# A change to a kernel

A Trainium2 kernel in Tile. Each change is traced through the code before it is run; then its result is given, and at the end why.

## The inputs

From the reference program:

~~~python
D_MODEL = 1024
BATCH = 1
SEQ = 512
DEPTH = 2
EPS_RMS = 1e-6
EPS_LN = 1e-5
W_CONV = D_MODEL
CONV_K = 31
W_POOL = D_MODEL
POOL_WINDOWS = (2, 4, 8, 16)
POOL_GROUPS = len(POOL_WINDOWS)
POOL_GW = W_POOL // POOL_GROUPS
W_EVEN_IN = 3 * W_CONV + 2 * W_POOL
W_EVEN_MIX = W_CONV + W_POOL
LRU_HEADS = 12
LRU_HD = 128
W_LRU = LRU_HEADS * LRU_HD
LRU_CONV_K = 4
LRU_C = 8.0
N_EVEN = (DEPTH + 1) // 2
N_ODD = DEPTH // 2
N_A_LAYERS = DEPTH // 2
N_B_LAYERS = DEPTH - N_A_LAYERS
SSM_GROUP = 16
SSM_GROUPS = D_MODEL // SSM_GROUP
SSM_STATE = 64
SSM_CHUNK = 128
DT_MIN = 1e-3
DT_MAX = 1e-1
HEAD_DIM = 64
N_HEADS = D_MODEL // HEAD_DIM
N_KV_HEADS = N_HEADS // 4
GQA_GROUP = N_HEADS // N_KV_HEADS
WINDOW = 128
ATTN_BLOCK = 128
ROPE_THETA = 500000.0
ROT_DIM = HEAD_DIM // 4
D_FF = 4 * D_MODEL
PLE_DIM = 256
RMS_EPS = 1e-6
NEG_INF = -1e30
_drawn_inputs = setup_inputs
def setup_inputs(seed=0):
    out = dict(first_inputs(seed))
    for name, value in second_inputs(seed + 1).items():
        if name != "x":
            out[name + "_2"] = value
    return out
def setup_inputs(seed=0):
    import zlib
    import numpy as np
    out = dict(_drawn_inputs(seed))
    spreads = {}
    factors = {'norm_even': 4.147,
     'conv_a_b': 8.0,
     'ln_a_g': 8.0,
     'ln_a_b': 8.0,
     'pool_b': 8.0,
     'norm_odd': 6.184,
     'b_rg': 8.0,
     'b_ig': 8.0,
     'norm_mix_2': 6.611,
     'ssm_lambda_re_2': 64.0,
     'ssm_log_dt_2': 2.714,
     'ssm_b_re_2': 3.684,
     'ssm_b_im_2': 3.704,
     'ssm_c_re_2': 3.753,
     'ssm_c_im_2': 3.718,
     'kv_norm_2': 8.0,
     'attn_sinks_2': 24.665,
     'norm_ple_2': 8.0,
     'norm_final_2': 7.99}
    for name, (base, spread) in spreads.items():
        noise = np.random.default_rng([zlib.crc32(name.encode()), seed]).standard_normal(out[name].shape)
        drawn = base * np.exp(spread * noise) if base else spread * noise
        out[name] = __import__('jax').numpy.asarray(drawn.astype(out[name].dtype))
    for name, factor in factors.items():
        out[name] = (out[name] * factor).astype(out[name].dtype)
    return out
~~~

## The kernel

This version passes the check below. Parts that the changes do not touch are left out, as marked.

~~~python
from contextlib import ExitStack, contextmanager, nullcontext
import numpy as np
import concourse.bass as bass
import concourse.tile as tile
from concourse import mybir
F32 = mybir.dt.float32
F32R = mybir.dt.float32r
I32 = mybir.dt.int32
BF16 = mybir.dt.bfloat16
AF = mybir.ActivationFunctionType
ALU = mybir.AluOpType
PSUM = bass.MemoryType.PSUM
T = 512
D = 1024
KC = 31
def pack_w(w):
    k, n = w.shape
    return np.ascontiguousarray(w.reshape(k // 128, 128, n // 128, 128).transpose(2, 1, 0, 3)).reshape(n // 128, 128, k)
def group_w(w):
    n, p, k = w.shape
    c = 1024 // k
    return np.ascontiguousarray(w.reshape(n // c, c, p, k).transpose(0, 2, 1, 3)).reshape(n // c, p, 1024)
def cols(v):
    return np.ascontiguousarray(v.reshape(-1, 128).T)
class Vecs:
    def __init__(self):
        self.parts, self.at, self.n = [], {}, 0
    def add(self, name, a):
        self.at[name] = (self.n, a.shape[1])
        self.parts.append(a)
        self.n += a.shape[1]
    def array(self):
        return np.ascontiguousarray(np.concatenate(self.parts, axis=1))
PF = np.arange(1024).reshape(8, 8, 16).transpose(0, 2, 1).reshape(-1)
PT = np.arange(512).reshape(64, 8).T.reshape(-1)
QH = np.array([[(2 * kp) * 4 + i, (2 * kp + 1) * 4 + i] for kp in range(2) for i in range(4)]).reshape(-1)
QP = (QH[:, None] * 64 + np.arange(64)[None]).reshape(-1)
def gcols(v):
    return cols(v[PF])
def pair_n(a):
    r = a.reshape((32, 2, 64) + a.shape[2:])
    r = np.moveaxis(r, 0, 2)
    return np.ascontiguousarray(r).reshape((128, 32) + a.shape[2:])
def host_layout(i):
    f = {}
    f["xT"] = np.ascontiguousarray(i["x"][0].T[PF]).reshape(8, 128, T)
    f["w_in_even"] = pack_w(i["w_in_even"][0][PF])
    f["pool_w"] = group_w(np.stack([pack_w(i["pool_w"][0, g]) for g in range(4)]).reshape(8, 128, 256))
    f["w_out_even"] = pack_w(i["w_out_even"][0][:, PF])
    f["w_in_odd"] = pack_w(i["w_in_odd"][0][PF])
    f["w_rig"] = np.stack([i["w_rg"][0], i["w_ig"][0]], axis=2).reshape(12, 128, 256)
    f["w_out_odd"] = pack_w(i["w_out_odd"][0][:, PF])
    f["pT"] = np.stack([i["p_2"][0, 0][PT].T.reshape(2, 128, T), i["p_2"][1, 0].T.reshape(2, 128, T)])
    f["w_proj"] = np.stack([group_w(pack_w(i["w_ple_proj_2"][l][:, PF])) for l in range(2)])
    f["w_gate"] = np.stack([pack_w(i["w_ple_gate_2"][l][PF][:, PF]) for l in range(2)])
    f["w_up"] = np.stack([pack_w(i["w_up_2"][l][PF]) for l in range(2)])
    f["w_down"] = np.stack([pack_w(i["w_down_2"][l][:, PF]) for l in range(2)])
    g = i["ssm_w_glu_2"][0][PF]
    f["w_glu"] = pack_w(np.concatenate([g[:, :1024][:, PF], g[:, 1024:][:, PF]], axis=1))
    f["w_k"] = pack_w(i["w_k_2"][PF])
    f["w_v"] = np.ascontiguousarray(i["w_v_2"][PF].reshape(2, 4, 128, 256).transpose(0, 2, 1, 3)).reshape(2, 128, 1024)
    f["w_q"] = pack_w(i["w_q_2"][0][PF][:, QP])
    f["w_o"] = np.stack([group_w(pack_w(i["w_o_2"][0][QP[:512]][:, PF])), group_w(pack_w(i["w_o_2"][0][QP[512:]][:, PF]))])
    b = lambda n: pair_n(i[n][0]).reshape(128, 8, 64).transpose(1, 0, 2)
    c = lambda n: pair_n(i[n][0].transpose(0, 2, 1)).reshape(128, 8, 64).transpose(1, 0, 2)
    g = lambda a: np.repeat(a.reshape(32, 2, 1, 16), 64, axis=2).reshape(8, 4, 128, 16).transpose(0, 2, 1, 3).reshape(8, 128, 64)
    f["bc"] = np.ascontiguousarray(np.concatenate([b("ssm_b_re_2"), b("ssm_b_im_2"), c("ssm_c_re_2"), c("ssm_c_im_2"),
                                                   g(i["final_norm"]), g(i["norm_mix_2"][0])], axis=2))
    v = Vecs()
    v.add("g_even", gcols(i["norm_even"][0]))
    v.add("conv_a_w", np.ascontiguousarray(i["conv_a_w"][0].reshape(KC, 8, 128).transpose(2, 1, 0)).reshape(128, 8 * KC))
    v.add("conv_a_b", cols(i["conv_a_b"][0]))
    v.add("ln_g", cols(i["ln_a_g"][0]))
    v.add("ln_b", cols(i["ln_a_b"][0]))
    v.add("pool_b", cols(i["pool_b"][0]))
    v.add("pool_scale", cols(i["pool_scale"][0]))
    v.add("g_odd", gcols(i["norm_odd"][0]))
    v.add("conv_c_w", np.ascontiguousarray(i["conv_c_w"][0].reshape(4, 12, 128).transpose(2, 1, 0)).reshape(128, 48))
    v.add("conv_c_b", cols(i["conv_c_b"][0]))
    v.add("b_rg", cols(i["b_rg"][0]))
    v.add("b_ig", cols(i["b_ig"][0]))
    v.add("lam", cols(i["lru_lambda"][0]))
    v.add("log_dt", np.repeat(i["ssm_log_dt_2"][0].reshape(32, 2).T, 64, axis=0))
    v.add("lam_re", pair_n(i["ssm_lambda_re_2"][0]))
    v.add("lam_im", pair_n(i["ssm_lambda_im_2"][0]))
    v.add("d", cols(i["ssm_d_2"][0]))
    v.add("g_fin1", gcols(i["final_norm"]))
    v.add("g_fin1_d", cols(i["final_norm"]))
    v.add("g_mix0_d", cols(i["norm_mix_2"][0]))
    for l in range(2):
        v.add(f"g_mix{l}", gcols(i["norm_mix_2"][l]))
# ... lines 92 to 94 left out
    v.add("g_fin2", gcols(i["norm_final_2"]))
    v.add("sinks", np.repeat(i["attn_sinks_2"][0][QH].reshape(1, 16), 128, axis=0))
    f["vecs"] = v.array()
    c = Vecs()
    c.add("ident", np.eye(128, dtype=np.float32))
    fix = np.zeros((128, 30), np.float32)
    o = 0
    for w in (2, 4, 8, 16):
        fix[:, o:o + w] = w / np.minimum(np.arange(1, w + 1), w).astype(np.float32)
        o += w
    c.add("fix", fix)
    c.add("eye16", np.tile(np.eye(16, dtype=np.float32), (8, 1)))
    c.add("chunk", np.repeat(np.arange(64, dtype=np.float32)[None], 128, axis=0))
    c.add("half", np.repeat(np.repeat(np.eye(2, dtype=np.float32)[::-1], 64, axis=0), 16, axis=1))
    c.add("not0", np.repeat((np.arange(64) > 0).astype(np.float32)[None], 128, axis=0))
    f["consts"] = c.array()
    inv = np.float32(500000.0) ** (-np.arange(0, 16, 2, dtype=np.float32) / np.float32(16))
    ang = np.arange(T, dtype=np.float32)[None, :] * inv[:, None].astype(np.float32)
    cs, sn = np.cos(ang, dtype=np.float32), np.sin(ang, dtype=np.float32)
    ct, st = np.ones((2, 64, T), np.float32), np.zeros((2, 64, T), np.float32)
    ct[:, 0:8], ct[:, 8:16], st[:, 0:8], st[:, 8:16] = cs, cs, -sn, sn
    f["rope"] = np.stack([ct.reshape(128, T), st.reshape(128, T)])
    qi = np.arange(128)[:, None] + 128
    kj = np.arange(256)[None, :]
    band = (kj <= qi) & (qi - kj < 128)
    mask = np.where(band, 0.0, -1e30).astype(np.float32)
    first = np.where(kj <= qi - 128, 0.0, -1e30).astype(np.float32)
    f["mask"] = np.concatenate([mask, first], axis=1)
    return f, v.at, c.at
class Kern:
    LOOK = 3
    X0, X1, WARM, EARLY, EAGER = 0, (0, 1), 24, 0, 2
    SMALLP, BN = 3000, 0
    NACT, CACT = range(8), range(0, 8, 2)
    LNC, LNS = (6, 3), (7, 2)
    YA, LNP, SQB, TS = 3, 2, 3, (8, 0, 0)
    SQX, EPOS = (0, 2, 5), (0, 4)
    BOOST = 400
    on_pool = frozenset(range(107))
    def __init__(self, ctx, tc, I, O, vat, cat):
        self.tc, self.nc, self.I, self.O = tc, tc.nc, I, O
        self.vat, self.cat = vat, cat
        P = lambda name, bufs, **k: ctx.enter_context(tc.tile_pool(name=name, bufs=bufs, **k))
        self.p_const = P("const", 1)
        self.p_raw = P("raw", 2)
        self.p_hi = P("whi", 3)
        self.p_lo = P("wlo", 3)
        self.p_h = P("h", 10)
        self.p_xg = P("xg", 16)
        self.p_s = P("small", 4)
        self.ps_st = P("stats", 1, space=PSUM)
        self.dram = P("dram", 1, space=bass.MemoryType.DRAM)
        self.chunks, self.prepped, self.next_prep, self.next_get = [], {}, 0, 0
    _uid = 0
    def uid(self):
        Kern._uid += 1
        return Kern._uid
    @contextmanager
    def phase(self, sq=("sq", 2), accs=1, **banks):
        u = self.uid()
        with self.tc.tile_pool(name=f"ps{u}", bufs=1, space=PSUM, reuse_waits="tile") as self.ps:
            with self.tc.tile_pool(name=f"l{u}", bufs=1, reuse_waits="tile") as self.p_l:
                self.banks, self.sq, self.accs = banks, sq, accs
                yield
    def H(self, name="h"):
        return self.p_h.tile([128, T], F32, tag="h", name=name)
    p_m = None
    def L(self, tag, bufs=1, dt=F32, shape=(128, T)):
        p = self.p_m if self.p_m and tag in ("acc", "sq", "rs") else self.p_l
        return p.tile(list(shape), dt, tag=tag, name=tag, bufs=bufs)
    def X(self):
        return [self.p_xg.tile([128, T], F32R, tag="xg", name="xg") for _ in range(2)]
    def LR(self, tag, bufs):
        return [self.L(tag, bufs, F32R) for _ in range(2)]
    def bank(self, tag="mm"):
        if tag == "st":
            return self.ps_st.tile([128, T], F32, tag="st", name="st")
        return self.ps.tile([128, T], F32, tag=tag, name=tag, bufs=self.banks[tag])
    def V(self, name, j=0, n=1):
        o, w = self.vat[name]
        return self.vecs[:, o + j:o + j + n]
    def act(self, out, in_, func, scale=1.0, bias=0.0):
        self.nc.scalar.activation(out=out, in_=in_, func=func, scale=scale, bias=bias)
    def tt(self, out, a, b, op, eng=None):
        (eng or self.nc.vector).tensor_tensor(out=out, in0=a, in1=b, op=op)
    def mul(self, out, a, b, eng=None):
        self.tt(out, a, b, ALU.mult, eng)
    def add(self, out, a, b, eng=None):
        self.tt(out, a, b, ALU.add, eng)
    def sub(self, out, a, b, eng=None):
        self.tt(out, a, b, ALU.subtract, eng)
    def stt(self, out, a, s, b, op0, op1):
        self.nc.vector.scalar_tensor_tensor(out=out, in0=a, scalar=s, in1=b, op0=op0, op1=op1)
    def ts(self, out, a, s1, op0, s2=None, op1=None, eng=None):
        (eng or self.nc.vector).tensor_scalar(out=out, in0=a, scalar1=s1, scalar2=s2, op0=op0, **({} if op1 is None else {"op1": op1}))
    def after(self, engine=mybir.EngineType.PE):
        return self.tc.issue_after([i for i in self.nc.cur_bb.bb.instructions if i.engine == engine][-1])
    def later(self, n):
        return self.tc.high_priority(offset=-n)
    def queue_w(self, ap, kt, tag=None):
        self.chunks.append((ap, kt, tag))
    def prep(self, n, tags=None):
# ... lines 197 to 201 left out
        with self.tc.high_priority(offset=self.BOOST if n > 3 else 0):
            raw = self.p_raw.tile([128, 1024], F32, tag="raw", name="raw")
            nc.sync.dma_start(out=raw[:, :w], in_=ap)
            hi = self.L(*tags[0], F32R, (128, m)) if tags else self.p_hi.tile([128, 1024], F32R, tag="hi", name="hi")
            self.act(hi[:, :w], raw[:, :w], AF.Copy)
            lo = self.L(*tags[1], F32R, (128, m)) if tags else self.p_lo.tile([128, 1024], F32R, tag="lo", name="lo")
            self.sub(lo[:, :w], raw[:, :w], hi.bitcast(F32)[:, :w], nc.gpsimd if n in self.on_pool else None)
        self.prepped[n] = (hi, lo)
    def get_w(self):
        n = self.next_get
        self.next_get += 1
        while self.next_prep <= min(n + self.LOOK, len(self.chunks) - 1, self.hold - 1):
            self.prep(self.next_prep)
            self.next_prep += 1
        return self.prepped.pop(n)
    def mm3(self, out, w, wk, x, start, stop):
        hi, lo = w
        xh, xl = x
        sl = slice(wk * 128, wk * 128 + 128)
        mm = self.nc.tensor.matmul
        mm(out, hi[:, sl], xh, start=start, stop=False)
        mm(out, hi[:, sl], xl, start=False, stop=False)
        mm(out, lo[:, sl], xh, start=False, stop=stop)
    def split(self, x, tiles, g=None):
        hi, lo = tiles
        if g is None:
            self.act(hi, x, AF.Copy)
            self.sub(lo, x, hi.bitcast(F32))
        else:
            self.act(hi, x, AF.Copy, scale=g)
            self.stt(lo, x, g, hi.bitcast(F32), ALU.mult, ALU.subtract)
        return hi, lo
    def mtile(self, xs, tag="mm", o=None):
        o = self.bank(tag) if o is None else o
        w = self.get_w()
        for k, x in enumerate(xs):
            self.mm3(o, w, k, x, k == 0, k == len(xs) - 1)
        return o
    def square_sum(self, hs, g=None, eng=None):
        acc = self.L("acc", self.accs)
        first = None
        for k, h in enumerate(hs):
            q = self.L(*self.sq)
            if eng:
                self.mul(q, h, h, eng)
            else:
                self.act(q, h, AF.Square, scale=1.0 if g is None else self.V(g, k))
            if k == 0:
                first = q
# ... lines 251 to 253 left out
    def sums(self, hs, w):
        n = w.shape[-1]
        st = self.bank("st")
        for k, h in enumerate(hs):
            q = self.p_xg.tile([128, T], F32, tag="xg", name="sq")
            self.act(q, h, AF.Square)
            for b in range(4):
                self.nc.tensor.matmul(st[:, b * n:b * n + n], q[:, b * 128:b * 128 + 128], w[:, k], start=k + b == 0, stop=k == 7 and b == 3)
        return st[:, 0:4 * n]
    def columns(self, acc, st, o):
        with self.tc.high_priority(offset=1500):
            for b in range(4):
                self.nc.tensor.matmul(st[:, o + b:o + b + 1], acc[:, b * 128:b * 128 + 128], self.ones[:, 0:1], start=True, stop=True)
    def rsqrt_col(self, v):
        w = v.shape[-1]
        s = self.p_s.tile([128, 16], F32, tag="rs", name="rs_s")
        y, e = s[:, 0:w], s[:, w:2 * w]
        with self.tc.high_priority(offset=1500):
            self.ts(y.bitcast(I32), v.bitcast(I32), -0.5, ALU.mult, float(0x5F3759DF), ALU.add)
            for _ in range(3):
                self.stt(e, y, -0.5, y, ALU.mult, ALU.mult)
                self.mul(e, e, v)
                self.stt(y, e, 1.5, y, ALU.add, ALU.mult)
        return y
    def rms_col(self, acc, eps=1e-6, tag="st"):
        st = self.bank(tag)
        self.columns(acc, st, 0)
        v = self.p_s.tile([128, 4], F32, tag="v", name="v_s")
        with self.tc.high_priority(offset=1500):
            self.ts(v, st[:, 0:4], 1.0 / D, ALU.mult, eps, ALU.add)
        return self.rsqrt_col(v)
    def spread_bank(self, d, tag="st"):
        with self.tc.high_priority(offset=1500):
            bc = self.bank(tag)
            for b in range(4):
                self.nc.tensor.matmul(bc[:, 128 * b:128 * b + 128], d[:, b:b + 1].to_broadcast([128, 128]), self.ident, start=True, stop=True)
        return bc
    def spread(self, d, bufs=1, tag="st"):
        out = self.L("rs", bufs)
        self.act(out, self.spread_bank(d, tag), AF.Copy)
        return out
    def rstd(self, hs, tag="st"):
        return self.spread(self.rms_col(self.square_sum(hs), tag=tag), tag=tag)
    def consts(self):
        nc = self.nc
        self.vecs = self.p_const.tile([128, self.I["vecs"].shape[1]], F32, name="vecs")
        nc.sync.dma_start(out=self.vecs, in_=self.I["vecs"])
        ct = self.p_const.tile([128, self.I["consts"].shape[1]], F32, name="ctile")
        nc.scalar.dma_start(out=ct, in_=self.I["consts"])
        C = lambda n: ct[:, self.cat[n][0]:self.cat[n][0] + self.cat[n][1]]
        self.ident, self.fix, self.eye16, self.chunk, self.not0 = (C(n) for n in ("ident", "fix", "eye16", "chunk", "not0"))
        self.half = C("half")
        self.halfpi = self.p_const.tile([128, 1], F32, name="halfpi")
        nc.gpsimd.memset(self.halfpi, 1.5707963267948966)
        self.ones = self.p_const.tile([128, 128], F32, name="ones")
        nc.vector.memset(self.ones, 1.0)
        o = self.bank("st")
        for _ in range(self.WARM):
            nc.tensor.matmul(o[:, 0:128], self.ones, self.ones, start=True, stop=True)
        warm = self.p_const.tile([128, 1], F32, name="warm")
        self.act(warm, self.halfpi, AF.Silu)
        self.tab, self.U, self.acc12 = [], [], []
    def load_x(self, ps=None):
        h = []
        for k in range(8):
            if ps is not None and k == self.X0:
                ps += self.proj_in(1, "big", 16)
            t = self.H("h")
            self.nc.sync.dma_start(out=t, in_=self.I["xT"][k])
            h.append(t)
            for _ in range(self.X1.count(k)):
                self.prep(self.next_prep)
                self.next_prep += 1
        return h
    def even(self, h, behind_norm, extra, tables):
        nc = self.nc
        hw = self.L("hw", 1, F32, (128, 8 * KC))
        self.ts(hw, self.V("conv_a_w", 0, 8 * KC), 0.5, ALU.mult)
        xu, acc = [], None
        for k in range(8):
            q = self.L("b", 9)
            if k in self.SQX:
                self.mul(q, h[k], h[k], nc.gpsimd)
            else:
                self.act(q, h[k], AF.Square)
            xu.append(self.split(h[k], self.LR("big", 16), self.V("g_even", k)))
            if k == 0:
                acc = q
# ... lines 342 to 344 left out
        first = [self.bank() for _ in range(4)]
        ws = [self.get_w() for _ in range(2)]
        for k in range(8):
            for o, w in zip(first, ws):
                self.mm3(o, w, k, xu[k], k == 0, k == 7)
        def more(i, ks):
            for k in ks:
                with self.after():
                    self.mm3(first[i], ws[i], k, xu[k], k == 0, k == 7)
        ws += [self.get_w() for _ in range(2)]
        more(2, range(self.EPOS[0]))
        st = self.bank("st")
        with self.after():
            self.columns(acc, st, 0)
        v = self.p_s.tile([128, 4], F32, tag="v", name="v_s")
        with self.tc.high_priority(offset=1500):
            self.ts(v, st[:, 0:4], 1.0 / D, ALU.mult, 1e-6, ALU.add)
        if self.BN == 0:
            behind_norm()
# ... lines 364 to 366 left out
        more(2, range(self.EPOS[0], self.EPOS[1]))
        with self.after():
            rb = self.spread_bank(rc)
        rs = self.L("rs")
        with self.tc.high_priority(offset=1500):
            self.act(rs, rb, AF.Copy)
        more(2, range(self.EPOS[1], 8))
        more(3, range(8))
        xg = []
        for k in range(8):
            n = self.L("pl", 3)
            self.stt(n, h[k], self.V("g_even", k), rs, ALU.mult, ALU.mult)
            xg.append(self.split(n, self.X()))
        us = []
        for c in range(8):
            th = self.L("th", 2)
            u = self.L("b", 9)
            if c < self.EAGER:
                pv, pg = first[2 * c:2 * c + 2]
                self.mul(th, pg, rs)
                pg = th
                self.mul(u, pv, rs)
                pv = u
            else:
                pv = self.mtile(xg)
                pg = self.mtile(xg)
            self.act(th, pg, AF.Tanh, scale=0.5)
            self.stt(u, th, 1.0, pv, ALU.add, ALU.mult)
            us.append(u)
            if c == self.EAGER - 1:
                if self.BN == 2:
                    behind_norm()
                extra()
        csum = None
        with self.later(4000):
            for c in range(0, 8, 2):
                cs = (c, c + 1)
                ps = [self.bank("cv") for _ in cs]
                for j in range(KC - 2, -1, -1):
                    s = KC - 1 - j
                    for q, y in zip(cs, ps):
                        w = hw[:, q * KC + j:q * KC + j + 1]
                        if s == 1:
                            self.act(y[:, 1:], us[q][:, :T - 1], AF.Identity, scale=w, bias=self.V("conv_a_b", q))
                            self.act(y[:, 0:1], self.ones[:, 0:1], AF.Copy, scale=self.V("conv_a_b", q))
                        else:
                            self.stt(y[:, s:], us[q][:, :T - s], w, y[:, s:], ALU.mult, ALU.add)
                for q, y in zip(cs, ps):
                    self.stt(us[q], us[q], hw[:, q * KC + KC - 1:q * KC + KC], y, ALU.mult, ALU.add)
                    if q == 1:
                        csum = self.L("b", 9)
                        self.add(csum, us[0], us[1])
                    elif q > 1:
                        self.add(csum, csum, us[q])
        conv = us
        yb, ds = [], {}
        def pooled(g):
            w = 2 << g
            ds[g] = []
            for c in range(2):
                pb = self.mtile(xg)
                v = self.L("v", 2)
                self.act(v, pb, AF.Copy)
                cur, sh = v, 1
                while sh < w:
                    n = self.L("pl", 3)
                    nc.scalar.copy(out=n[:, :sh], in_=cur[:, :sh])
                    self.add(n[:, sh:], cur[:, sh:], cur[:, :T - sh])
                    cur, sh = n, sh * 2
                o = w - 2
                self.mul(cur[:, :w], cur[:, :w], self.fix[:, o:o + w])
                self.stt(v, cur, 1.0 / w, v, ALU.mult, ALU.subtract)
                ds[g].append(self.split(v, self.LR("d", 6)))
        pooled(0)
        for g in range(4):
# ... lines 442 to 444 left out
            for c in range(2):
                pg = self.mtile(xg)
                sg = self.L("gt", 3)
                self.act(sg, pg, AF.Silu)
                gates.append(sg)
            if g % 2 == 0:
                pw = self.get_w()
            for c in range(2):
                op = self.bank()
                for k in range(2):
                    self.mm3(op, pw, (g % 2) * 4 + c * 2 + k, ds[g][k], k == 0, k == 1)
                t = gates[c]
                self.stt(t, op, self.V("pool_b", 2 * g + c), t, ALU.add, ALU.mult)
                yb.append(self.split(t, self.LR("big", 16), self.V("pool_scale", 2 * g + c)))
        mu = self.bank("st")
        nc.tensor.matmul(mu, self.ones, csum, start=True, stop=True)
        qs = []
        for c in range(9):
            if c < 8:
                with self.after(mybir.EngineType.DVE) if c else nullcontext():
                    self.stt(conv[c], mu, -1.0 / D, conv[c], ALU.mult, ALU.add)
                q = self.L("sq", self.SQB)
                self.act(q, conv[c], AF.Square)
                qs.append(q)
            if c == 2:
                acc = self.L("acc")
            if c > 1:
                with self.after(mybir.EngineType.DVE):
                    self.add(acc, acc if c > 2 else qs[0], qs[c - 1])
        for m in range(8):
            o = self.mtile(yb)
            self.add(h[m], o, h[m])
        ga, ya = [], []
        for c in range(8):
            pg, w = self.bank(), self.get_w()
            for k in range(8):
                if (c, k) == self.LNC:
                    with self.after():
                        rc = self.rms_col(acc, 1e-5)
                    tables(1)
                if (c, k) == self.LNS:
                    with self.after():
                        lrs = self.spread(rc)
                with self.after() if self.LNC <= (c, k) <= self.LNS else nullcontext():
                    self.mm3(pg, w, k, xg[k], k == 0, k == 7)
            g = self.L("big", 16)
            self.act(g, pg, AF.Silu)
            ga.append(g)
        def normed(c):
            self.mul(conv[c], conv[c], lrs)
            self.act(conv[c], conv[c], AF.Silu, scale=self.V("ln_g", c), bias=self.V("ln_b", c))
        def gated(c):
            self.mul(conv[c], conv[c], ga[c])
        def halved(c):
            ya.append(self.split(conv[c], self.LR("big", 16)))
        for c in range(10 + self.LNP):
            for f, k in ((normed, c), (gated, c - self.LNP), (halved, c - self.LNP - 1)):
                if 0 <= k < 8:
                    with self.after(mybir.EngineType.DVE) if c else nullcontext():
                        f(k)
        tables(2)
        n = self.YA
        ws, os = [self.get_w() for _ in range(n)], [self.bank() for _ in range(n)]
        for k in range(8):
            for o, w in zip(os, ws):
                self.mm3(o, w, k, ya[k], k == 0, k == 7)
        for m in range(8):
            o = os[m] if m < n else self.mtile(ya)
            self.add(h[m], o, h[m])
        return h
    def queue_even(self):
        I = self.I
# ... lines 517 to 531 left out
    G, LAG, XR = 2, 3, 2
    ODD_MS = (range(0, 7), range(7, 8))
    LRU = 300
    def queue_odd(self):
        I = self.I
        for n in range(-self.LAG, 12):
            if n + self.LAG < 12:
                self.queue_w(I["w_in_odd"][n + self.LAG], 8)
            if n >= 0:
                self.queue_w(I["w_rig"][n], 2, "wr")
                self.queue_w(I["w_in_odd"][12 + n], 8)
        for ms in self.ODD_MS:
            for q in range(2):
                for m in ms:
                    self.queue_w(I["w_out_odd"][m][:, 768 * q:768 * q + 768], 6)
    def odd(self, h):
        nc = self.nc
        xg = [self.split(h[k], self.X(), self.V("g_odd", k)) for k in range(8)]
        acc = self.square_sum(h)
        rs = None
        ysp = []
        heads = {}
        G = self.G
        for n in range(-self.LAG, 12):
            if n + self.LAG < 12:
                n += self.LAG
                px = self.mtile(xg)
                if rs is None:
                    rs = self.spread(self.rms_col(acc))
                xr = self.L("xr", self.XR)
                self.mul(xr, px, rs)
                xc = self.L("xc", 2 + self.LAG)
                self.act(xc, xr, AF.Identity, scale=self.V("conv_c_w", 4 * n + 3), bias=self.V("conv_c_b", n))
                for j in range(3):
                    s = 3 - j
                    self.stt(xc[:, s:], xr[:, :T - s], self.V("conv_c_w", 4 * n + j), xc[:, s:], ALU.mult, ALU.add)
                heads[n] = xc, self.split(xc, self.LR("xs", 2 + 2 * self.LAG))
                n -= self.LAG
            if n < 0:
# ... lines 571 to 576 left out
            if n % G == 0:
                grp = [self.L(t, 2, F32, (128, G, T)) for t in ("x", "i", "gt")]
            x, i, gt = (t[:, n % G] for t in grp)
            self.act(x, pr, AF.Sigmoid, bias=self.V("b_rg", n))
            self.act(i, pi, AF.Sigmoid, bias=self.V("b_ig", n))
            self.ts(x, x, self.sp4[:, n:n + 1], ALU.mult, 0.0, ALU.add, eng=nc.gpsimd)
            self.mul(i, i, xc, nc.gpsimd)
            pg = self.mtile(xg, "yp")
            self.mul(gt, pg, rs)
            if n % G == G - 1:
                with self.later(self.LRU):
                    ysp += self.lru(*grp)
        out = [None] * 8
# ... lines 590 to 598 left out
        return out
    def lru(self, x, i, gt):
        nc = self.nc
        e, u = (self.L(t, 1, F32, (128, self.G, T)) for t in "eu")
        self.act(u, gt, AF.Tanh, scale=0.5)
        self.stt(gt, u, 1.0, gt, ALU.add, ALU.mult)
        self.act(u, x, AF.Tanh)
        self.act(e, x, AF.Exp, scale=-2.0)
        self.act(x, u, AF.Sqrt)
        self.ts(e, e, 0.5, ALU.mult, 0.5, ALU.add, eng=nc.gpsimd)
        self.stt(u, u, 1.0, e, ALU.add, ALU.mult)
        self.stt(u, u, 2.0, e, ALU.subtract, ALU.mult)
        self.stt(x, u, -2.0, x, ALU.mult, ALU.mult)
        self.mul(x, x, i)
        self.ts(u, u, -2.0, ALU.mult, -1.0, ALU.add, eng=nc.gpsimd)
        ys = []
        for k in range(self.G):
            y = e[:, k]
            nc.vector.tensor_tensor_scan(out=y, data0=u[:, k], data1=x[:, k], initial=0.0, op0=ALU.mult, op1=ALU.add)
            self.stt(y, y, 0.5, gt[:, k], ALU.mult, ALU.mult)
            ys.append(self.split(y, self.LR("y", 24)))
        return ys
    def odd_out(self, m, o, h):
        n = self.H("h3")
        v = lambda a: a.rearrange("p (c s) -> p s c", s=8)
        self.add(n.rearrange("p (s c) -> p s c", s=8), v(o), v(h))
        if len(self.tab):
            r = self.L("xc", 2 + self.LAG)
            self.act(r.rearrange("p (s c) -> p s c", s=8), n.rearrange("p (s c) -> p s c", s=8)[:, ::-1], AF.Copy)
            du = self.dram.tile([128, T], F32, name=f"du{m}")
            self.nc.gpsimd.dma_start(out=du.rearrange("(s h) (g c) -> h g s c", s=8, g=8).rearrange("h g s c -> (h g) s c"),
                                     in_=r.rearrange("p (s c) -> p s c", s=8))
            U = self.p_xg.tile([128, 8, 64], F32, tag="xg", name="U")
            self.nc.gpsimd.dma_start(out=U.rearrange("p g c -> p (g c)"), in_=du)
            self.U.append(U)
            for k, g in enumerate((1.0, self.V("g_fin1", m))):
                q = self.L(*(self.sq if m else ("acc", 2)))
                self.act(q, n, AF.Square, scale=g)
                if m == 0:
                    self.acc12.append(q)
# ... lines 639 to 641 left out
    def exp_small(self, x, w, P, out=None):
        nc = self.nc
        k, r, p = P("xs_k"), P("xs_r"), P("xs_p")
        self.ts(k, x, 1.4426950408889634, ALU.mult, 126.0, ALU.min)
        self.ts(k, k, -126.0, ALU.max, 12582912.0, ALU.add)
        self.ts(k, k, -12582912.0, ALU.add)
        self.stt(r, k, -0.693359375, x, ALU.mult, ALU.add)
        self.stt(r, k, 2.12194440054690583e-4, r, ALU.mult, ALU.add)
        self.ts(p, r, 1.0 / 5040, ALU.mult)
        for c in (1 / 720, 1 / 120, 1 / 24, 1 / 6, 0.5, 1.0):
            self.stt(p, p, c, r, ALU.add, ALU.mult)
        self.ts(k, k, 127.0, ALU.add, 8388608.0, ALU.mult)
        ki = P("xs_i", I32)
        nc.vector.tensor_copy(out=ki, in_=k)
# ... lines 656 to 658 left out
    def odd_vectors(self):
        P = lambda nm, dt=F32: self.L("sv_" + nm, 1, dt, (128, 12))
        lam = self.V("lam", 0, 12)
        na, u, s, z, p, q = P("na"), P("su"), P("ss"), P("sz"), P("sp"), P("sq")
        self.act(na, lam, AF.Abs)
        self.ts(na, na, -1.0, ALU.mult)
# ... lines 665 to 675 left out
        C = lambda nm, w: self.p_const.tile([128, w], F32, name=nm)
# ... lines 677 to 688 left out
        src = x
# ... lines 690 to 695 left out
    def table_small(self):
        nc = self.nc
        P = lambda n, dt=F32: self.L("ts_" + n, 1, dt, (128, 32))
# ... lines 699 to 704 left out
        th = P("th")
        self.mul(th, lim, dt)
        r = self.reduce_angle(th, 32, None, "sa")
        sn, cs, sh, ab = P("sn"), P("cs"), P("sh"), P("ab")
        with self.tc.high_priority(offset=1500):
# ... lines 710 to 747 left out
        m8, th8 = self.p_const.tile([128, 32], F32, name="m8"), P("th8")
# ... lines 749 to 755 left out
    SHARED, OWN, HOT, TLATE = 4, 8, 9000, 8000
    def tables(self, small):
        nc = self.nc
        Q = lambda n, w, bufs=1: self.L("tq_" + n, bufs, F32, (128, w))
# ... lines 760 to 769 left out
        for ft in range(8):
            eng = nc.gpsimd if ft < self.OWN else nc.vector
            eng2 = nc.gpsimd if ft < self.SHARED else nc.vector
            tS, tO, tM, tR = (self.dram.tile([p, w], F32, name=f"{n}{ft}")
# ... lines 774 to 785 left out
            for q in range(2):
# ... lines 787 to 813 left out
                F = lambda n, b=1: Q(n, 256, b).rearrange("p (a j h) -> p a j h", a=2, j=8)
                def cmul(out, a, b, c, d, op, eng):
                    u = F("u" if eng is nc.gpsimd else "u2")
                    self.tt(out, a, b, ALU.mult, eng)
                    self.tt(u, c, d, ALU.mult, eng)
                    self.tt(out, out, u, op, eng)
# ... lines 820 to 872 left out
    def proj_in(self, l, tag, bufs):
        ps = []
        for k in range(2):
            t = self.L(tag, bufs)
            self.nc.sync.dma_start(out=t, in_=self.I["pT"][l, k])
            ps.append(t)
        return ps
    def proj(self, l, ps, tag, bufs, out_tag, out_bufs):
        xs = [self.split(t, self.LR(tag, bufs)) for t in ps]
        out = self.dram.tile([8, 128, T], F32, name=f"proj{l}")
        w = []
        def block(m):
            if m % 4 == 0:
                w.append(self.get_w())
            o = self.bank()
            for k in range(2):
                self.mm3(o, w[-1], (m % 4) * 2 + k, xs[k], k == 0, k == 1)
            t = self.L(out_tag, out_bufs)
            self.act(t, o, AF.Copy)
            self.nc.scalar.dma_start(out=out[m], in_=t)
        return out, block
    def queue_proj(self, l):
        for c in range(2):
            self.queue_w(self.I["w_proj"][l, c], 8)
    hold = 10000
    def queue_glu(self):
        self.hold = len(self.chunks) + 2
        for m in range(8):
            self.queue_w(self.I["w_glu"][m], 8)
            self.queue_w(self.I["w_glu"][8 + m], 8)
    GLAG, FILL, AHEAD = 5, (4, 2, 1, 3, 1, 1, 1, 1, 1, 1), 1
    B0P = B1P = ()
    SEQ = 1
    def s5(self, h, fill, glu):
        nc = self.nc
        U = self.U
        ys = []
        live = {}
        Rs = []
        def enter(ft):
            tS, tO, tM, tR = self.tab[ft]
            S = self.L("x", 2, F32, (128, 2, 512))
            if ft % 2:
                O = [self.p_xg.tile([128, 4, 128], F32, tag="xg", name="O") for _ in range(2)]
            else:
                o = self.L("i", 2, F32, (128, 8, 128))
                O = o[:, 0:4], o[:, 4:8]
# ... lines 920 to 930 left out
        def rotations(*fts):
            for ft in fts:
                R = self.L("y", 24, F32, (128, 2, 256))
                nc.sync.dma_start(out=R.rearrange("p r n -> p (r n)"), in_=self.tab[ft][3])
                Rs.append(R)
# ... lines 936 to 940 left out
        def behind(f, *a, **k):
            with self.after():
                f(*a, **k)
        def fillers(n):
            for _ in range(n):
                behind(*next(blocks))
# ... lines 947 to 951 left out
        s = self.p_s.tile([128, 24], F32, tag="st", name="st_s")
        v, t = s[:, 0:8], s[:, 8:12]
        with self.tc.high_priority(offset=1500):
# ... lines 955 to 960 left out
        with self.tc.high_priority(offset=1500):
# ... lines 962 to 981 left out
        def states(ft):
            S, O, M = live[ft]
# ... lines 984 to 991 left out
            C, N = (R[:, k].rearrange("p (a c) -> p a c", a=4) for k in range(2))
# ... lines 993 to 1016 left out
        def leave(ft):
# ... lines 1018 to 1030 left out
            dy = self.dram.tile([128, T], F32, name=f"dy{ft}")
# ... lines 1032 to 1045 left out
        def part(i, k):
            self.mm3(gb[i], gw[i], k, ys[k], k == 0, k == 7)
        enter(2)
        def advance(ft):
            states(ft)
            live["dve"] = [i for i in nc.cur_bb.bb.instructions if i.engine == mybir.EngineType.DVE][-1]
# ... lines 1052 to 1084 left out
    def glu(self, h, ys, gb):
        for m in range(8):
            pa, pb = (gb[2 * m + k] if m < 2 else self.mtile(ys) for k in range(2))
            s = self.L("xs", 2 + 2 * self.LAG)
            self.act(s, pb, AF.Tanh, scale=0.5)
            self.stt(s, s, 1.0, pa, ALU.add, ALU.mult)
            self.stt(h[m], s, 0.5, h[m], ALU.mult, ALU.add)
        return h
    def queue_mlp(self, l):
        I = self.I
        for half in range(2):
            for m in range(16):
                self.queue_w(I["w_up"][l, 16 * half + m], 8)
            for m in range(8):
                for q in range(2):
                    k = 2048 * half + 1024 * q
                    self.queue_w(I["w_down"][l, m][:, k:k + 1024], 8)
# ... lines 1102 to 1105 left out
        for half in range(2):
# ... lines 1107 to 1134 left out
    def rstd_of(self, acc):
        return self.spread(self.rms_col(acc))
    def queue_gate(self, l):
        for m in range(8):
            self.queue_w(self.I["w_gate"][l, m], 8)
# ... lines 1140 to 1165 left out
    def queue_attn(self):
        I = self.I
        for m in range(2):
            self.queue_w(I["w_k"][m], 8)
        for n, c in (("v", (0, 1)), ("q", (0, 1))) if self.VF else (("q", (0, 1)), ("v", (0, 1))):
            for m in c:
                self.queue_w(I["w_" + n][m], 8)
        for m in range(2, 8):
            self.queue_w(I["w_q"][m], 8)
        for kp in range(2):
            for m in range(4):
                self.queue_w(I["w_o"][kp, m], 8)
    def roped(self, o, n, tiles, scale):
        nc = self.nc
        q = self.L("rq", self.RQ)
# ... lines 1181 to 1189 left out
        hi, lo = tiles
        self.act(hi, q, AF.Copy, scale=scale)
        self.stt(lo, q, scale, hi.bitcast(F32), ALU.mult, ALU.subtract)
        return hi, lo
    def attention(self, h):
        nc = self.nc
        mm = nc.tensor.matmul
        big = lambda: self.L("o", 4, F32R, (128, 4, T))
# ... lines 1198 to 1215 left out
        rs = self.spread(rc)
# ... lines 1217 to 1221 left out
        qs, live, outs = {}, {}, {}
        def query(n, part, tag="mm"):
            if part == 0:
                live["q"] = self.bank(tag), self.get_w()
            o, w = live["q"]
            for k in range(4 * part, 4 * part + 4):
                self.mm3(o, w, k, xq[k], k == 0, k == 7)
            if part:
                qs[n] = self.roped(o, n, self.LR("q", 8), 0.125)
# ... lines 1231 to 1249 left out
        def scores(u):
# ... lines 1251 to 1254 left out
            P = self.L("P", 2, F32, (128, 2, 2, 256))
            sm = self.p_s.tile([128, 24], F32, tag="sm", name="sm")
# ... lines 1257 to 1287 left out
        def turned(u):
            s, b = divmod(u, 4)
            P = live[u]
# ... lines 1291 to 1332 left out
        def output(kp, m, tag):
            if m % 2 == 0:
                live["w"] = self.get_w()
            o = self.bank(tag)
            for k in range(4):
                self.mm3(o, live["w"], (m % 2) * 4 + k, [x[:, k] for x in outs[kp]] if kp else outs[kp][k], k == 0, k == 3)
            self.add(h[m], o, h[m])
        def behind(f, *a):
            if self.FORCE:
                with self.after():
                    f(*a)
            else:
                f(*a)
# ... lines 1346 to 1353 left out
        for _ in range(self.APRE[0]):
# ... lines 1355 to 1374 left out
    SQP, RQ, VF, ROPEQ = 1, 2, 0, 1
    APRE = 2, 0
    AFILL = 2, 1, 1, 1, 1, 1, 1, 1, 1, 1, 1, 1, 1, 1, 1, 1
    ORDER = "sfvft"
    ORDER0 = "fsft"
    FORCE = True
    HALVES = slice(0, 256), slice(256, 512)
    def final(self, h):
# ... lines 1383 to 1395 left out
        with self.after(mybir.EngineType.DVE):
            for c in self.HALVES:
                bs = range(c.start // 128, c.stop // 128)
                st, bc = self.bank("st"), self.bank()
                v = self.p_s.tile([128, 4], F32, tag="v", name="v_s")
# ... lines 1401 to 1416 left out
    FPOOL = 0, 4
    def store(self, h):
        q = self.nc.sync, self.nc.scalar, self.nc.gpsimd
        for k in range(8):
            q[k % 2].dma_start(out=self.O["yT"][k], in_=h[k])
    def run(self, upto="final"):
        stages = ["even", "odd", "s5", "glu", "mlp0", "ple0", "attn", "mlp1", "ple1", "final"]
        last = stages.index(upto)
        on = lambda n: stages.index(n) <= last
# ... lines 1426 to 1460 left out
            def extra():
                if on("odd"):
                    with self.after(mybir.EngineType.DVE), self.later(3000):
                        self.odd_vectors()
                if on("s5"):
                    self.ft = self.tables(self.small)
                    tables(0)
            def behind_norm():
                if on("s5"):
                    if self.BN:
                        with self.after(mybir.EngineType.DVE):
                            self.small = next(small)
                    else:
                        self.small = next(small)
            def tables(i):
                if on("s5"):
                    with self.later(self.TLATE if i == 0 else 0), self.after(mybir.EngineType.DVE) if i else nullcontext():
                        for _ in range(self.TS[i]):
                            next(self.ft)
# ... lines 1480 to 1484 left out
                    def fill():
                        blocks = []
                        for l in range(1 if early else 2):
                            pj[l], block = self.proj(l, self.proj_in(l, "xs", 2 + 2 * self.LAG), "y", 24, "y", 24)
                            blocks += [(block, m) for m in range(8)]
                        return blocks
# ... lines 1491 to 1496 left out
        with self.tc.tile_pool(name="m", bufs=1, reuse_waits="tile") as self.p_m:
# ... lines 1498 to 1514 left out
def kernel(**inputs):
# ... lines 1516 to 1519 left out
    ins = {k: nc.dram_tensor(f"in_{k}", a.shape, mybir.dt.from_np(a.dtype), kind="ExternalInput").ap() for k, a in feeds.items()}
    outs = {"yT": nc.dram_tensor("out_yT", (8, 128, T), F32, kind="ExternalOutput").ap()}
# ... lines 1522 to 1530 left out
~~~

## The check

Each version is built for the chip and then run in the instruction-level simulator with its race detector on. The run must end, and the outputs must be finite and agree with the reference within bounds. A version can fail by a data race, a semaphore race, a deadlock, NaN or inf, wrong values, a read of memory that it has not written, or a refusal by the build. The simulator fills memory that was never written with NaN and refuses most reads of bytes that still belong to an earlier tile. Tile gives a tile its slot at its first write; tiles of one tag take their slots in the order in which the code first writes them, while other ready work may be reordered; a deadlock over slots is found when the kernel is built. The race detector takes semaphore waits and drains, with what follows from them, as order. Queue order serves between TensorE's matmuls and transposes, except in the row-tile case below; on another engine it does not order a compute instruction's write after an earlier compute instruction's read, whatever the distance. It also counts as data races, when nothing orders them, two engines on one PSUM bank and 32-partition quadrant, reads included; two matmuls from different row tiles of one tiling mode into one bank and quadrant; and two Pool instructions in which different Q7 cores both read or both write the same 16 partitions, the cores being counted from each operand's start partition. A wait on an engine's compute instruction covers its earlier compute instructions. Most reads of SBUF or PSUM bytes last written under another tensor's name are refused, padding included.

## Change 1, to the kernel above

~~~diff
--- before.py
+++ after.py
@@ -41,6 +41,12 @@
     r = a.reshape((32, 2, 64) + a.shape[2:])
     r = np.moveaxis(r, 0, 2)
     return np.ascontiguousarray(r).reshape((128, 32) + a.shape[2:])
+def conv_rows(w):
+    k, a, o, p = np.arange(3)[:, None, None, None], np.arange(4)[:, None, None], np.arange(4)[:, None], np.arange(4)
+    j = KC - 1 - (4 * (4 * k - a + 3) + p - o)
+    taps = np.where(((j >= 0) & (j < KC))[..., None], w[np.clip(j, 0, KC - 1)], np.float32(0))
+    r = taps.reshape(3, 4, 4, 4, 8, 16, 8).transpose(4, 1, 6, 2, 0, 5, 3)
+    return np.ascontiguousarray(r).reshape(8, 128, 192)
 def host_layout(i):
     f = {}
     f["xT"] = np.ascontiguousarray(i["x"][0].T[PF]).reshape(8, 128, T)
@@ -68,8 +74,8 @@
                                                    g(i["final_norm"]), g(i["norm_mix_2"][0])], axis=2))
     v = Vecs()
     v.add("g_even", gcols(i["norm_even"][0]))
-    v.add("conv_a_w", np.ascontiguousarray(i["conv_a_w"][0].reshape(KC, 8, 128).transpose(2, 1, 0)).reshape(128, 8 * KC))
-    v.add("conv_a_b", cols(i["conv_a_b"][0]))
+    f["conv_a_w"] = conv_rows(i["conv_a_w"][0])
+    v.add("conv_a_b", np.repeat(i["conv_a_b"][0].reshape(32, 32).T, 4, axis=0))
     v.add("ln_g", cols(i["ln_a_g"][0]))
     v.add("ln_b", cols(i["ln_a_b"][0]))
     v.add("pool_b", cols(i["pool_b"][0]))
@@ -106,6 +112,7 @@
     c.add("eye16", np.tile(np.eye(16, dtype=np.float32), (8, 1)))
     c.add("chunk", np.repeat(np.arange(64, dtype=np.float32)[None], 128, axis=0))
     c.add("half", np.repeat(np.repeat(np.eye(2, dtype=np.float32)[::-1], 64, axis=0), 16, axis=1))
+    c.add("own", np.tile(np.repeat(np.eye(8, dtype=np.float32), 4, axis=0), (4, 1)))
     c.add("not0", np.repeat((np.arange(64) > 0).astype(np.float32)[None], 128, axis=0))
     f["consts"] = c.array()
     inv = np.float32(500000.0) ** (-np.arange(0, 16, 2, dtype=np.float32) / np.float32(16))
@@ -129,6 +136,7 @@
     LNC, LNS = (6, 3), (7, 2)
     YA, LNP, SQB, TS = 3, 2, 3, (8, 0, 0)
     SQX, EPOS = (0, 2, 5), (0, 4)
+    TAPP = ()
     BOOST = 400
     on_pool = frozenset(range(107))
     def __init__(self, ctx, tc, I, O, vat, cat):
@@ -302,7 +310,7 @@
         nc.scalar.dma_start(out=ct, in_=self.I["consts"])
         C = lambda n: ct[:, self.cat[n][0]:self.cat[n][0] + self.cat[n][1]]
         self.ident, self.fix, self.eye16, self.chunk, self.not0 = (C(n) for n in ("ident", "fix", "eye16", "chunk", "not0"))
-        self.half = C("half")
+        self.half, self.own = C("half"), C("own")
         self.halfpi = self.p_const.tile([128, 1], F32, name="halfpi")
         nc.gpsimd.memset(self.halfpi, 1.5707963267948966)
         self.ones = self.p_const.tile([128, 128], F32, name="ones")
@@ -327,8 +335,6 @@
         return h
     def even(self, h, behind_norm, extra, tables):
         nc = self.nc
-        hw = self.L("hw", 1, F32, (128, 8 * KC))
-        self.ts(hw, self.V("conv_a_w", 0, 8 * KC), 0.5, ALU.mult)
         xu, acc = [], None
         for k in range(8):
             q = self.L("b", 9)
@@ -377,7 +383,48 @@
             n = self.L("pl", 3)
             self.stt(n, h[k], self.V("g_even", k), rs, ALU.mult, ALU.mult)
             xg.append(self.split(n, self.X()))
-        us = []
+        conv, csum, ready = [None] * 8, None, {}
+        def phases(c, u):
+            cu = self.dram.tile([128, T], F32, name=f"cu{c}")
+            nc.sync.dma_start(out=cu, in_=u)
+            zs = []
+            for q in range(4):
+                z = self.L("big", 16).rearrange("p (g t) -> p g t", g=4)
+                nc.gpsimd.memset(z[0:96, :, 0:3], 0.0)
+                for a in range(4):
+                    src = bass.AP(cu.tensor, cu.offset + 16384 * q, [[128, 32], [4096, 4], [1, 125 + a]])
+                    nc.sync.dma_start(out=z[32 * a:32 * a + 32, :, 3 - a:128], in_=src)
+                zs.append(z)
+            ready[c] = zs
+        def taps(c):
+            wd = self.L("wd", 2, F32, (128, 192))
+            nc.sync.dma_start(out=wd, in_=self.I["conv_a_w"][c])
+            self.act(wd, wd, AF.Copy, scale=0.5)
+            ws = []
+            for k in range(3):
+                w = self.L(*(("sq", self.SQB), ("gt", 3))[c % 2])
+                self.tt(w.rearrange("p (g d o) -> p g d o", g=16, d=8),
+                        wd[:, 64 * k:64 * k + 64].rearrange("p (g o) -> p g o", g=16).unsqueeze(2).to_broadcast([128, 16, 8, 4]),
+                        self.own.unsqueeze(1).unsqueeze(3).to_broadcast([128, 16, 8, 4]), ALU.mult, nc.gpsimd if c in self.TAPP else None)
+                ws.append(w)
+            ready[c] = ready[c], ws
+        def convolve(c):
+            zs, ws = ready.pop(c)
+            y = self.bank("cv")
+            for q in range(4):
+                for k in range(3):
+                    for g in range(4):
+                        w = ws[k][:, 32 * (4 * q + g):32 * (4 * q + g) + 32]
+                        with self.after():
+                            nc.tensor.matmul(y[32 * g:32 * g + 32, 128 * q + 4 * k:128 * q + 128], w, zs[q][:, g, 0:128 - 4 * k],
+                                             start=k == 0, stop=k == 2, tile_position=(0, 32 * g))
+            o = self.L("b", 9)
+            for q in range(4):
+                self.act(o[:, 128 * q:128 * q + 128], y[:, 128 * q:128 * q + 128], AF.Identity, bias=self.V("conv_a_b", 4 * c + q))
+            cy = self.dram.tile([T, 128], F32, name=f"cy{c}")
+            nc.scalar.dma_start(out=cy.rearrange("(q p) t -> p q t", p=128), in_=o.rearrange("p (q t) -> p q t", q=4))
+            conv[c] = self.L("b", 9)
+            nc.sync.dma_start(out=conv[c], in_=cy.rearrange("(h p) t -> h (p t)", p=4))
         for c in range(8):
             th = self.L("th", 2)
             u = self.L("b", 9)
@@ -385,46 +432,34 @@
                 pv, pg = first[2 * c:2 * c + 2]
                 self.mul(th, pg, rs)
                 pg = th
-                self.mul(u, pv, rs)
-                pv = u
+                m = self.L("pl", 3)
+                self.mul(m, pv, rs)
+                pv = m
             else:
                 pv = self.mtile(xg)
                 pg = self.mtile(xg)
             self.act(th, pg, AF.Tanh, scale=0.5)
-            self.stt(u, th, 1.0, pv, ALU.add, ALU.mult)
-            us.append(u)
+            p4 = lambda x: x.rearrange("p (t o) -> p t o", o=4)
+            self.stt(u.rearrange("p (o t) -> p t o", o=4), p4(th), 1.0, p4(pv), ALU.add, ALU.mult)
+            phases(c, u)
             if c == self.EAGER - 1:
                 if self.BN == 2:
                     behind_norm()
                 extra()
-        csum = None
-        with self.later(4000):
-            for c in range(0, 8, 2):
-                cs = (c, c + 1)
-                ps = [self.bank("cv") for _ in cs]
-                for j in range(KC - 2, -1, -1):
-                    s = KC - 1 - j
-                    for q, y in zip(cs, ps):
-                        w = hw[:, q * KC + j:q * KC + j + 1]
-                        if s == 1:
-                            self.act(y[:, 1:], us[q][:, :T - 1], AF.Identity, scale=w, bias=self.V("conv_a_b", q))
-                            self.act(y[:, 0:1], self.ones[:, 0:1], AF.Copy, scale=self.V("conv_a_b", q))
-                        else:
-                            self.stt(y[:, s:], us[q][:, :T - s], w, y[:, s:], ALU.mult, ALU.add)
-                for q, y in zip(cs, ps):
-                    self.stt(us[q], us[q], hw[:, q * KC + KC - 1:q * KC + KC], y, ALU.mult, ALU.add)
-                    if q == 1:
-                        csum = self.L("b", 9)
-                        self.add(csum, us[0], us[1])
-                    elif q > 1:
-                        self.add(csum, csum, us[q])
-        conv = us
+            if c:
+                taps(c - 1)
+            if c > 1:
+                convolve(c - 2)
         yb, ds = [], {}
         def pooled(g):
             w = 2 << g
             ds[g] = []
             for c in range(2):
                 pb = self.mtile(xg)
+                if g == 0:
+                    if c == 0:
+                        taps(7)
+                    convolve(6 + c)
                 v = self.L("v", 2)
                 self.act(v, pb, AF.Copy)
                 cur, sh = v, 1
@@ -456,6 +491,9 @@
                 t = gates[c]
                 self.stt(t, op, self.V("pool_b", 2 * g + c), t, ALU.add, ALU.mult)
                 yb.append(self.split(t, self.LR("big", 16), self.V("pool_scale", 2 * g + c)))
+        csum = self.L("b", 9)
+        for c in range(1, 8):
+            self.add(csum, csum if c > 1 else conv[0], conv[c])
         mu = self.bank("st")
         nc.tensor.matmul(mu, self.ones, csum, start=True, stop=True)
         qs = []
@@ -494,9 +532,10 @@
             self.mul(conv[c], conv[c], lrs)
             self.act(conv[c], conv[c], AF.Silu, scale=self.V("ln_g", c), bias=self.V("ln_b", c))
         def gated(c):
-            self.mul(conv[c], conv[c], ga[c])
+            v = ga[c].rearrange("p (t o) -> p o t", o=4)
+            self.mul(v, conv[c].rearrange("p (o t) -> p o t", o=4), v)
         def halved(c):
-            ya.append(self.split(conv[c], self.LR("big", 16)))
+            ya.append(self.split(ga[c], self.LR("big", 16)))
         for c in range(10 + self.LNP):
             for f, k in ((normed, c), (gated, c - self.LNP), (halved, c - self.LNP - 1)):
                 if 0 <= k < 8:
~~~

### Trace

**Step 1. The hunks, in order.**
- `conv_rows`: new host packing of the 31 taps to shape (8, 128, 192).
- `host_layout`: `conv_a_w` leaves the vector array and becomes its own input; `conv_a_b` becomes [128, 32]; a constant `own` [128, 8] is added.
- `TAPP = ()` and `self.own` are added; `hw` is removed.
- New `phases`, `taps`, `convolve`: DRAM tiles `cu`, `cy`; tags `big` (16), `wd` (2), `sq` (3), `gt` (3), `b` (9); PSUM tag `cv`.
- The `u` loop writes in phase order through a view; the DVE convolution goes; `convolve` calls are placed in the loop and in `pooled(0)`.
- `csum` is summed after the pooling groups.
- `gated` now writes into `ga[c]`; `halved` splits `ga[c]`.

**Step 2. Do the weights compute the same convolution?** Row 32a+4d+o of `z` holds U[4(s-3+a)+o] at column s. For an output column t the operand column is t-4k, so the lag to phase p is 4(4k-a+3)+p-o, and `j = KC - 1 - (...)` is that tap. Lags 0 to 30 need 4k-a+3 from 0 to 8, and k in 0..2 with a in 0..3 gives 0 to 11. The transpose `(4, 1, 6, 2, 0, 5, 3)` gives partition (a, d, o) and free (k, g, phase), 3·16·4 = 192. The factor 0.5 moves to `self.act(wd, wd, AF.Copy, scale=0.5)`. The values agree.

**Step 3. Is `z` wholly written before the matmul reads it?** For a=0 the DMA fills columns 3..127, for a=1 2..127, for a=2 1..127, for a=3 0..127. `memset(z[0:96, :, 0:3], 0.0)` supplies the rest; its overlaps with the DMAs are ordered by the tracked write-after-write. The last source element for q=3, a=3 is 49152+3968+12288+127 = 65535 of 65536, in bounds. The source is a hand-built pattern on `cu.tensor`; it names the same tensor that the store into `cu` wrote, so the dependency can be tracked by that handle.

**Step 4. PSUM.** Each q and column tile g starts with k=0 over columns 128q..128q+127, then k=1 and k=2 add on columns 4k onward. The Trainium skill's PSUM page says that `first_mm` clears bits over the bank and written quadrants but leaves data, so the start of q=1 spoils nothing of the finished q=0. Row tile is 0 throughout and the output partition 32g matches `tile_position=(0, 32 * g)`. Does the ACT read of q=0 meet the PE write of q=3 in the same bank? All 48 matmuls are issued in the code before the first `self.act(o[:, ...`, and same-bank accesses by two engines are serialized at bank level. Closed.

**Step 5. Operands of `taps`.** The output view has free dims 16, 8, 4; the two inputs use zero steps. The Trainium skill's scalar-operand page gives tensor_tensor three 3-D patterns, which this fits. Both inputs start at partition 0. `own` comes from the constants DMA.

**Step 6. Slots of `sq`, `gt`, `b`.** `taps(2)` needs the three `sq` slots of `taps(0)`; at c=2 `convolve(0)` is coded, and `taps(2)` comes at c=3. `taps(7)` follows `convolve(5)`. For `b`, at `convolve(7)` seven `conv` tiles, `o` and `conv[7]` make at most 9 of 9. Then eight `conv` and `csum` make 9. Closed.

**Step 7. Output order.** `cy` row q·128+32g+4d+p equals 4·channel+p, so `conv[c]` has free order (phase, t). The mean, variance and `lrs` all stay in that order. The bias column 4c+q with partition (g, d, p) matches. `gated` views `ga[c]` as p o t from (t o) and multiplies in place, so `ga[c]` ends in natural order. Values hold.

**Step 8. `big` in the first half.** The 16 `xu` tiles are released by the `first` matmuls. `phases(0)` to `phases(3)` take 16; `phases(4)` takes the four of `convolve(0)`, coded two trips earlier. The 16 `yb` tiles come after `convolve(7)` and are released by `o = self.mtile(yb)`. Closed there.

**Step 9. `big` at the end: does the longer life of `ga` fit?** The order of first writes is `ga[0..7]`, then the pairs of `ya`. Formerly `gated(7)` was the last reader of `ga[7]`, at c=9, and `halved(7)`, at c=10, read `conv[7]`; with all `ga` gone, 16 `ya` tiles met 16 slots. Now `ya.append(self.split(ga[c], self.LR("big", 16)))` reads `ga[c]`.

First trip: 8 `ga` plus `hi` and `lo` is 10; then `ga[0]` goes, leaving 9. Middle trip, k=3: before it 5 `ga` and 6 `ya` are live, 11; with the pair 13. Last trip, k=7: before it `ga[7]` and 14 `ya` tiles are live, 15. `self.act(hi, x, AF.Copy)` takes slot 16. `self.sub(lo, x, hi.bitcast(F32))` needs a seventeenth.

**Step 10. Can any of the 16 be freed first?** `ga[7]` is `x` in that very `sub`, so its release waits for the `sub`. `hi` of pair 7 is read by it as well, and then by matmuls. Pairs 0 to 6 are read by every one of the eight output tiles, m=3..7 through `self.mtile(ya)` included. Each such accumulation ends with `ya[7]`, whose `lo` is the tile without a slot. With `YA` = 3 the first three outputs wait for `ya[7]` too at k=7, and until then their weights hold the three `whi` slots, so the weights of m=3 to m=7 find none. No slot can be released, whatever the schedule: the `sub` waits for itself.

**Step 11. Space.** Vectors lose 224 columns (896 bytes), `hw` 992; `wd` adds 1536 and `own` 32. Growth is negative.

**Step 12. Weighing.** The convolution, its layouts and its PSUM use hold on the printed lines. The residual doubt is how the builder takes the hand-built DRAM pattern. The slot cycle in `big` at `halved(7)` is certain on every order and is met when the kernel is built, so the forecast is a deadlock.

Verdict before the run: it deadlocks (chance of passing: 4 in 100).

### Result

The version deadlocked.

~~~text
DeadlockException: Deadlock detected!
Tile hi_4510 (needed by I-4511, InstActivation from kernel.py::185) is waiting for a slot of tag 'hi' (without tag= or offset=, a tile's tag is its name) of pool 'whi' (bufs=3); all of that tag's slots are held by hi_4331, hi_4364, hi_4415.
Tile raw_4520 (needed by I-4521, InstDMACopy from kernel.py::212) is waiting for a slot of tag 'raw' (without tag= or offset=, a tile's tag is its name) of pool 'raw' (bufs=2); all of that tag's slots are held by raw_4508, raw_4514.
Tile big_4505 (needed by I-4507, InstTensorTensor from kernel.py::187) is waiting for a slot of tag 'big' (without tag= or offset=, a tile's tag is its name) of pool 'l1' (bufs=16); all of that tag's slots are held by big_4450, big_4462, big_4463, big_4469, big_4470, big_4476, big_4477, big_4483, big_4484, big_4490, big_4491, big_4495, big_4496, big_4500, big_4501, big_4504.
If the tiles on a line above must be live at the same time, raise bufs= for their tag or give some of them another tag.
  line 1561, in kernel: with tile.TileContext(nc, schedule_with_timeline_sim=True) as tc:
~~~

## Trying a fix

Steps 9 and 10 found this: `big_4505`, wanted by the InstTensorTensor `I-4507`, is pair 7's `lo`; `big_4450` is `ga[7]`, `big_4504` its `hi`, and the other fourteen are pairs 0 to 6. `whi` and `raw` queue behind. The product needs a slot outside `big`.

~~~diff
--- before.py
+++ after.py
@@ -533,8 +533,10 @@
             self.act(conv[c], conv[c], AF.Silu, scale=self.V("ln_g", c), bias=self.V("ln_b", c))
         def gated(c):
-            v = ga[c].rearrange("p (t o) -> p o t", o=4)
-            self.mul(v, conv[c].rearrange("p (o t) -> p o t", o=4), v)
+            v = lambda x: x.rearrange("p (t o) -> p o t", o=4)
+            n = self.L("b", 9)
+            self.mul(v(n), conv[c].rearrange("p (o t) -> p o t", o=4), v(ga[c]))
+            conv[c] = n
         def halved(c):
-            ya.append(self.split(ga[c], self.LR("big", 16)))
+            ya.append(self.split(conv[c], self.LR("big", 16)))
         for c in range(10 + self.LNP):
             for f, k in ((normed, c), (gated, c - self.LNP), (halved, c - self.LNP - 1)):
~~~

Each `ga[c]` now ends at `gated(c)`, so pair 7 finds fourteen `ya` tiles and fills 16 of 16. In `b`, the first product takes the slot that `csum` leaves after the `mu` matmul, and before each later one the preceding old `conv` tile has given a slot back: at most 9 of 9, with no added space. The permutation writes a separate tile. The residual risk is a fault that the deadlock hid, above all tracking of the hand-built DRAM reads of `cu`. Chance of passing: 77 in 100.

The patched version passed the check.

The run confirms that the `big` cycle is gone and that `b` holds the products; the patched version was not run on a chip. The patch cures the fault and gives up only the in-place product in `ga[c]`; the convolution stays. "The product needs a slot outside `big`" is too strong: a seventeenth `big` slot would also hold pair 7's `lo`, if SBUF had room for its 2 KiB per partition, which no run shown here tried. The hand-built reads of `cu` passed too; the run did not test them alone.

## Why change 1 failed

The rule is from the message: a tile waits while all of its tag's slots are held. A source that shares its tag with the pair split from it needs one slot until the `sub` is done, besides the pair's two. Before the change, `gated` wrote into `conv[c]` and `halved` split that `b` tile, so all of `ga` was gone when the last pair came to the 16 slots of the code's `bufs`.

On a chip. The build stops while the instructions are being ordered, so no program exists and nothing reaches a chip.

The trace in hindsight. The forecast was right. Steps 9 and 10 decided it, and both hold: the count of 15 live tiles before the last pair, and the cycle through the eight outputs. Recounted and found right: 48 matmuls per `convolve`, last source element 65535, vectors 224 columns smaller, at most 9 of 9 `b` tiles at `convolve(7)`. Step 3 rested on a guess, that the dependency "can be tracked by that handle" for the hand-built pattern. The deadlocked build left it open; the patched version keeps that pattern and passed, so the check accepted it.

To carry over. When a change makes a product stay in a tile whose tag also receives the pairs split from it, count the tag's live tiles at the last split, the source included, and ask whether any slot can be released without the waiting write itself or work that has to come after it.
